# A change to a kernel

A Trainium2 kernel in raw Bass. Each change is traced through the code before it is run; then its result is given, and at the end why.

## The inputs

From the reference program:

~~~python
D_MODEL = 1024
BATCH = 1
SEQ = 512
DEPTH = 2
CHUNK = 64
N_META = 16
D_FF = 2816
N_BRANCH = 3
BRANCH_W = 512
RW_HEADS = 8
RW_HEAD = 64
RW_LORA_W = 64
RW_LORA_A = 64
RW_LORA_G = 128
RW_COLS = 3 * BRANCH_W + RW_LORA_W + RW_LORA_A + RW_LORA_G
RW_GN_EPS = 64e-5
ML_HEADS = 4
ML_HEAD = 128
ML_CONV = 4
ML_CHUNK = 64
ML_COLS = 4 * BRANCH_W + 2 * ML_HEADS
DSA_HEADS = 8
DSA_HEAD = 64
DSA_LATENT = 128
IDX_HEADS = 8
IDX_HEAD = 64
TOPK_MAX = 256
QBLOCK = 128
DSA_COLS = BRANCH_W + DSA_LATENT + IDX_HEADS * IDX_HEAD + IDX_HEAD + IDX_HEADS
GATE_COLS = N_BRANCH * D_MODEL
N_IN = RW_COLS + ML_COLS + DSA_COLS + GATE_COLS
NORM_EPS = 1e-6
kernel_name = "hybrid_rwkv7_mlstm_dsa_macaron_encoder"
_drawn_inputs = setup_inputs
def setup_inputs(seed: int = 0) -> dict:
    key = jax.random.key(seed)
    ks = iter(jax.random.split(key, 32))
    f32 = jnp.float32
    def nrm(shape, scale):
        return jax.random.normal(next(ks), shape, f32) * scale
    return {
        "x": nrm((BATCH, SEQ, D_MODEL), 1.0),
        "meta_tokens": nrm((N_META, D_MODEL), 1.0),
        "norm_gain": 1.0 + nrm((DEPTH, 6, D_MODEL), 0.02),
        "ffn_w_in": nrm((DEPTH, 2, D_MODEL, 2 * D_FF), D_MODEL ** -0.5),
        "ffn_w_out": nrm((DEPTH, 2, D_FF, D_MODEL), D_FF ** -0.5),
        "w_in": nrm((DEPTH, D_MODEL, N_IN), D_MODEL ** -0.5),
        "rw_mu": jax.random.uniform(next(ks), (DEPTH, RW_COLS), f32),
        "rw_w0": jnp.linspace(-6.5, -1.5, BRANCH_W, dtype=f32) + nrm((DEPTH, BRANCH_W), 0.1),
        "rw_w_up": nrm((DEPTH, RW_LORA_W, BRANCH_W), RW_LORA_W ** -0.5),
        "rw_a0": nrm((DEPTH, BRANCH_W), 0.1),
        "rw_a_up": nrm((DEPTH, RW_LORA_A, BRANCH_W), RW_LORA_A ** -0.5),
        "rw_g_up": nrm((DEPTH, RW_LORA_G, BRANCH_W), RW_LORA_G ** -0.5),
        "rw_k_k": 0.85 + nrm((DEPTH, BRANCH_W), 0.02),
        "rw_k_a": 1.0 + nrm((DEPTH, BRANCH_W), 0.02),
        "rw_r_k": nrm((DEPTH, RW_HEADS, RW_HEAD), 0.1),
        "rw_gn_gain": 1.0 + nrm((DEPTH, BRANCH_W), 0.02),
        "rw_gn_bias": nrm((DEPTH, BRANCH_W), 0.02),
        "ml_conv_w": nrm((DEPTH, ML_CONV, 2 * BRANCH_W), ML_CONV ** -0.5),
        "ml_conv_b": nrm((DEPTH, 2 * BRANCH_W), 0.02),
        "ml_i_bias": nrm((DEPTH, ML_HEADS), 0.1),
        "ml_f_bias": jnp.linspace(3.0, 6.0, ML_HEADS, dtype=f32) + nrm((DEPTH, ML_HEADS), 0.1),
        "ml_norm_gain": 1.0 + nrm((DEPTH, BRANCH_W), 0.02),
        "dsa_kv_norm": 1.0 + nrm((DEPTH, DSA_LATENT), 0.02),
        "dsa_w_uk": nrm((DEPTH, DSA_HEADS, DSA_HEAD, DSA_LATENT), DSA_HEAD ** -0.5),
        "dsa_w_uv": nrm((DEPTH, DSA_HEADS, DSA_LATENT, DSA_HEAD), DSA_LATENT ** -0.5),
        "w_branch": nrm((DEPTH, N_BRANCH, BRANCH_W, D_MODEL), BRANCH_W ** -0.5),
        "w_out": nrm((DEPTH, D_MODEL, D_MODEL), D_MODEL ** -0.5),
    }
def setup_inputs(seed=0):
    import zlib
    import numpy as np
    out = dict(_drawn_inputs(seed))
    spreads = {}
    factors = {'rw_k_k': 3.073,
     'rw_gn_gain': 2.938,
     'ml_conv_b': 2.812,
     'ml_i_bias': 64.0,
     'ml_norm_gain': 2.836,
     'dsa_kv_norm': 3.766}
    for name, (base, spread) in spreads.items():
        noise = np.random.default_rng([zlib.crc32(name.encode()), seed]).standard_normal(out[name].shape)
        drawn = base * np.exp(spread * noise) if base else spread * noise
        out[name] = __import__('jax').numpy.asarray(drawn.astype(out[name].dtype))
    for name, factor in factors.items():
        out[name] = (out[name] * factor).astype(out[name].dtype)
    return out
~~~

## The kernel

This version passes the check below. Parts that the changes do not touch are left out, as marked.

~~~python
import math
from contextlib import ExitStack
import numpy as np
import concourse.bass as bass
from concourse import mybir
F32 = mybir.dt.float32
F32R = mybir.dt.float32r
ALU = mybir.AluOpType
ACT = mybir.ActivationFunctionType
AX = mybir.AxisListType.X
ds = bass.ds
P = 128
D_MODEL, SEQ, N_META, DEPTH, D_FF = 1024, 512, 16, 2, 2816
T = SEQ + N_META
H2 = T // 2
KD = D_MODEL // P
# ... lines 17 to 23 left out
N_IN = C_GATE + 3 * D_MODEL
EPS = 1e-6
# ... lines 26 to 34 left out
    0, 48, 80, 88, 102, 106, 110, 114, 118, 122, 126, 130, 134)
G_END = 135
T_R, T_K, T_V, T_WA, T_G = 0, 4, 8, 12, 13
T_MQ, T_MK, T_MV, T_MO = 14, 18, 22, 26
# ... lines 39 to 44 stand in the diff
    def __init__(self, t0):
        self.t0 = t0
        self.a, self.n = (2, H2) if t0 == 0 else (1, T - t0)
    def span(self, a):
# ... lines 49 to 52 left out
class Chain:
    def __init__(self, eng, s):
        self.eng, self.s, self.n, self.base = eng, s, 0, 0
    def __call__(self, ins):
        self.n += 1
        ins.then_inc(self.s, 1)
# ... lines 59 to 66 left out
def build_program(nc, x, meta_tokens, norm_gain, ffn_w_in, ffn_w_out, w_in, rw_mu, rw_w0, rw_w_up,
# ... lines 68 to 71 left out
    with ctx:
# ... lines 73 to 77 left out
        def S(name):
            if name not in named:
                if len(named) == len(signals):
                    signals.append(sem(f"signal{len(signals)}"))
                named[name] = signals[len(named)]
            return named[name]
# ... lines 84 to 86 left out
        PS = ctx.enter_context(nc.psum_tensor("PS", [P, 8, 512], F32))
        h = sb(ctx, "h", [P, KD, T])
        fo = sb(ctx, "fo", [P, KD, T])
        uh = sb(ctx, "u_high", [P, KD, T], F32R)
        ul = sb(ctx, "u_low", [P, KD, T], F32R)
        ssq = nc.alloc_sbuf_tensor_at("ssq", [P, 3, T], F32, offset=nc.sbuf_base - 3 * T * 4)
        ident = sb(ctx, "ident", [P, P])
        ones = sb(ctx, "ones", [P, P])
# ... lines 95 to 101 left out
        dve_own, act_own, pool_own, pe_own = sem("dve_own"), sem("act_own"), sem("pool_own"), sem("pe_own")
# ... lines 103 to 109 left out
        def exact(dst, wh, wl, xh, xl, first, final):
            nc.tensor.matmul(dst, wh, xh, start=first, stop=False)
# ... lines 112 to 121 left out
        def token_sums(src, weights, nw):
            for m in range(4):
                for j, (t0, n) in enumerate(ST_):
                    c = 4 * nw * j + nw * m
                    last = nc.tensor.matmul(PS[0:n, 0, c:c + nw], src(m)[:, t0:t0 + n], weights, start=True, stop=True)
            return last
        def token_sums_out(rq, nw, a, b, op0, op1):
            c = 4 * nw * (len(ST_) - 1)
            n = ST_[-1][1]
            nc.vector.tensor_scalar(rq[:, 0:c], PS[:, 0, 0:c], a, b, op0, op1)
            return nc.vector.tensor_scalar(rq[0:n, c:c + 4 * nw], PS[0:n, 0, c:c + 4 * nw], a, b, op0, op1)
        def token_spread(lhs, m):
# ... lines 134 to 139 stand in the diff
            return ap.rearrange("p (a n) -> p a n", a=2)
        class Params:
            def __init__(self, st):
                self.pa = sb(st, "pa", [P, P])
                self.pb = sb(st, "pb", [P, P])
            def load(self, sp, l):
# ... lines 146 to 152 left out
                for src in (rw_mu, rw_w0, rw_a0, rw_k_k, rw_k_a, None, rw_gn_gain, rw_gn_bias,
                            ml_norm_gain, dsa_kv_norm):
                    if src is None:
# ... lines 156 to 159 left out
                    n = src.shape[-1] // P
                    sp.dma_start(pb[at:at + n, :], src[ds(l, 1)].rearrange("a (k p) -> (a k) p", p=P)
# ... lines 162 to 164 left out
            def turn(self, pe, bank):
                pe.wait_ge(S("params_come"), 13 * 16)
                nc.tensor.transpose(bank[:, 0:G_MU], self.pa[0:G_MU, :], ident[0:G_MU, 0:G_MU])
                n = G_END - G_MU
                nc.tensor.transpose(bank[:, G_MU:G_END], self.pb[0:n, :], ident[0:n, 0:n]
                                    ).then_inc(S("params_turned"), 1)
            def out(self, v, bank):
                v.wait_ge(S("params_turned"), 1)
                nc.vector.tensor_copy(prm[:], bank[:, 0:G_END]).then_inc(S("params"), 1)
        def phase_start(st):
            xt = sb(st, "xt", [P, 5, D_MODEL])
            firstp = Params(st)
            with nc.Block() as block:
# ... lines 178 to 183 left out
                @block.gpsimd
                def _(g):
                    own = Chain(g, pool_own)
                    own(g.memset(ident[:], 0.0))
# ... lines 188 to 194 stand in the diff
                        own(g.tensor_copy(eye2[b:b + 64, :], ident[b:b + 64, b:b + 64]))
                    own(g.memset(pairmask[:], 1.0))
                    for b in (0, 64):
                        v = pairmask[b:b + 64]
# ... lines 199 to 205 left out
                    for kind, (value, step, base) in enumerate(
# ... lines 207 to 216 left out
                def _(pe):
                    pe.wait_ge(S("ident"), 1)
                    for j, (t0, n) in enumerate(QT):
                        pe.wait_ge(S(f"tokens_come{j}"), 16)
                        for q in range(2):
                            if j >= 4:
                                pe.wait_ge(S("h_out"), 2 * (j - 4) + q + 1)
                            for f in range(4):
                                c = (4 * q + f) * P
                                last = nc.tensor.transpose(PS[:, 2 * (j % 4) + q, f * P:f * P + n],
                                                           xt[0:n, j, c:c + P], ident[0:n, 0:n])
# ... lines 228 to 233 stand in the diff
                    nc.vector.memset(ssq[:], 0.0).then_inc(dve_own, 1)
                    for j, (t0, n) in enumerate(QT):
                        for q in range(2):
                            v.wait_ge(S("turned"), 2 * j + q + 1)
                            nc.vector.tensor_copy(h[:, 4 * q:4 * q + 4, t0:t0 + n], PS[:, 2 * (j % 4) + q].rearrange(
                                "p (f n) -> p f n", n=P)[:, :, 0:n]).then_inc(S("h_out"), 1)
                    firstp.out(v, PS[:, 2])
        class Lead:
            def __init__(self, st, ring, pre, banks, later):
# ... lines 243 to 249 stand in the diff
                return prm[:, self.pre + k:self.pre + k + 1]
            def root(self, act, x):
                act.wait_ge(S("recip"), x + 1)
                nc.scalar.activation(self.rq[:, x], self.rq[:, x], ACT.Sqrt).then_inc(S("rsqrt"), 1)
            def scalar(self, act, between=None):
                nc.scalar.activation(self.rq[:, 0], ones[:, 0:8], ACT.Sqrt).then_inc(S("table"), 1)
# ... lines 256 to 260 left out
                for k in range(KD):
                    act.wait_ge(S("h_new"), k + 1)
                    if self.later:
                        nc.scalar.activation(uh[:, k], h[:, k], ACT.Copy, scale=self.gain(k)).then_inc(S("u_high"), 1)
                    if k >= 2:
                        act.wait_ge(S("h_summed"), k - 1)
                    nc.scalar.activation(self.ring[k % 2], h[:, k], ACT.Square).then_inc(S("squares"), 1)
# ... lines 268 to 272 left out
                else:
                    self.root(act, 1)
                    for k in range(KD):
                        act.wait_ge(S("normed"), k + 1)
# ... lines 277 to 287 stand in the diff
                    last = nc.tensor.matmul(self.spread[:, t0:t0 + n],
                                            self.rq[0:n, x, j:j + 1].broadcast_to([n, P]), ident[0:n, 0:n],
                                            start=True, stop=True)
                last.then_inc(S("spread"), 1)
            def occupy(self, pe, count):
# ... lines 293 to 307 stand in the diff
                    last = nc.tensor.matmul(self.wide_sums[:, a], ones[:], self.ring[k % 2][:, a * H2:(a + 1) * H2],
                                            start=k == 0, stop=k == KD - 1)
                last.then_inc(S("h_summed"), 1)
            def factor(self, v, own, x):
# ... lines 312 to 319 stand in the diff
                own = Chain(v, S("norm_own"))
                v.wait_ge(S("table"), 1)
                own(nc.vector.memset(self.rq[:], 1.0))
                v.wait_ge(S("summed"), 1)
                self.factor(v, own, 0)
                v.wait_ge(S("spread"), 1)
                def low(k):
                    v.wait_ge(S("u_high"), k + 1)
                    nc.vector.scalar_tensor_tensor(out=ul[:, k], in0=h[:, k], scalar=self.gain(k),
                                                   in1=uh[:, k].bitcast(F32), op0=ALU.mult, op1=ALU.subtract
# ... lines 330 to 338 stand in the diff
                    low(KD - 1)
                v.wait_ge(S("h_summed"), KD)
                if self.later:
                    own(nc.vector.tensor_scalar(halves(rs[:]), self.wide_sums, 1.0 / D_MODEL, EPS, ALU.mult, ALU.add))
# ... lines 343 to 347 left out
                def subtract(k):
                    v.wait_ge(S("u_high"), k + 1)
                    nc.vector.tensor_tensor(ul[:, k], self.ring[k % 4], uh[:, k].bitcast(F32), ALU.subtract
                                            ).then_inc(S("u_low"), 1)
                for k in range(KD):
                    if k >= 4:
                        v.wait_ge(S("u_low"), k - 3)
                    nc.vector.scalar_tensor_tensor(out=self.ring[k % 4], in0=h[:, k], scalar=self.gain(k),
# ... lines 356 to 360 left out
        def phase_post_norm(st):
            lead = Lead(st, None, None, (4, 6, 0), False)
            with nc.Block() as block:
                @block.scalar
                def _(act):
                    lead.scalar(act)
                @block.tensor
                def _(pe):
                    lead.tensor_post(pe)
                @block.vector
                def _(v):
                    lead.vector(v)
        class Out:
# ... lines 374 to 379 left out
            def put(self, act, m, ready):
# ... lines 381 to 385 left out
                if m >= 2:
                    act.wait_ge(S("added"), max(1, m - 2))
                nc.scalar.activation(cut.of(ssq[:, m % 2]), ps, ACT.Square).then_inc(S("out_squares"), 1)
                nc.scalar.activation(cut.of(fo[:, m]), ps, ACT.Copy, scale=self.gs[:, m:m + 1]
                                     ).then_inc(S("out_put"), 1)
            def add(self, v):
                for m in range(1, KD - 1):
                    v.wait_ge(S("out_squares"), m + 1)
                    if m == 1 and self.cut.t0:
                        nc.vector.memset(ssq[:, 1:3, 0:self.cut.t0], 0.0)
                    if m > 1:
                        v.wait_ge(S("added"), m - 1)
                    t = slice(self.cut.t0, T)
                    nc.vector.tensor_tensor(ssq[:, 2, t], ssq[:, 2, t] if m > 1 else ssq[:, 0, t], ssq[:, m % 2, t],
                                            ALU.add).then_inc(S("added"), 1)
        def phase_ffn(hh, hl, l, which, pre, gain, cut):
            with ExitStack() as st:
# ... lines 403 to 412 left out
                first = [(t, k0) for k0 in (0, 4) for t in range(2)] + [(t, k0) for t in (2, 3) for k0 in (0, 4)]
                out = Out(st, gain, 0.5, S("unit_done"), cut)
                lead = Lead(st, [hid[:, 0], hid[:, 1]], pre, (4, 6, 0), True)
                nextp = Params(st) if which and l + 1 < DEPTH else None
                with nc.Block() as block:
                    @block.sync
                    def _(sp):
                        def load(n, r, src):
                            sp.wait_ge(S("split"), n + 1)
                            sp.sem_inc(S("asked"), 1)
                            sp.dma_start(W[:, r, 0:src.shape[1]], src).then_inc(landed[r], 16)
                        sp.sem_inc(S("split"), R)
                        for n, (t, k0) in enumerate(first):
                            load(n, n % R, wi[:, k0:k0 + 4, t // 2 * P + t % 2 * D_FF:t // 2 * P + t % 2 * D_FF + P])
                        if nextp:
                            nextp.load(sp, l + 1)
# ... lines 429 to 449 left out
                    def _(pe):
# ... lines 451 to 464 left out
                        lead.tensor_post(pe)
                        for k in range(KD):
# ... lines 467 to 472 left out
                            lead.tensor_square(pe, k)
# ... lines 474 to 480 left out
                        for u in range(NOUT):
                            m, (k0, nk) = u // len(PARTS), PARTS[u % len(PARTS)]
                            pe.wait_ge(S("split"), NIN + u + 1 + R)
                            if k0 == 0:
                                if m < 4:
                                    pe.wait_ge(dve_evac, 2 * KF + m + 1)
                                else:
                                    pe.wait_ge(S("out_put"), m - 3)
# ... lines 489 to 493 left out
                                    last = exact(PS[:, 2 * (m % 4) + a, 0:cut.n], WH[:, u % R, k - k0], WL[:, u % R, k - k0],
                                                 hh[:, k, half], hl[:, k, half], k == 0, k == KF - 1)
                            last.then_inc(S("unit_done"), 1)
# ... lines 497 to 505 stand in the diff
                            act.wait_ge(landed[r], 16 * turn + 16)
                            act.wait_ge(S("unit_done"), n + 1)
                            act.sem_inc(S("act_passed"), 1)
                            nc.scalar.activation(WH[:, r, 0:nk], W[:, r, 0:nk], ACT.Copy).then_inc(S("high"), 1)
# ... lines 510 to 515 left out
                        lead.scalar(act, first_high)
# ... lines 517 to 535 left out
                    def _(v):
                        lead.vector(v)
# ... lines 538 to 563 left out
                        out.add(v)
                        if nextp:
                            v.wait_ge(S("gs"), 1)
                            nextp.out(v, PS[:, 0])
# ... lines 568 to 571 left out
        def phase_merge(gates, vg, y_of, mh, ml, ring, l, gain, cut, st):
            R = 4
            W, WH, WL = ring
# ... lines 575 to 590 left out
            at_unit = {u: i for i, u in enumerate(units)}
# ... lines 592 to 596 left out
            with nc.Block() as block:
                @block.sync
                def _(sp):
                    for u, (kind, s, m, k0) in enumerate(units):
# ... lines 601 to 604 left out
                        src = (wb[:, 4 * s:4 * s + 4, m * P:(m + 1) * P] if kind == "b" else
                               wo[:, k0:k0 + 4, m * P:(m + 1) * P] if kind == "o" else
                               wv[:, k0:k0 + 4, C_GATE + s * D_MODEL + m * P:C_GATE + s * D_MODEL + (m + 1) * P])
                        sp.dma_start(W[:, u % R], src).then_inc(landed[u % R], 16)
# ... lines 609 to 650 left out
                def _(pe):
                    for u, (kind, s, m, k0) in enumerate(units):
# ... lines 653 to 663 left out
                        else:
                            if k0 == 0:
# ... lines 666 to 669 left out
                                else:
                                    pe.wait_ge(S("out_put"), m - 3)
                            dst, x, high_, low_, nk = PS[:, 2 * (m % 4):2 * (m % 4) + cut.a, 0:cut.n], k0, mh, ml, KD
                        for j in range(4):
                            if kind == "b" and m == 0:
                                pe.wait_ge(S("y_low"), 4 * s + j + 1)
                            if kind == "o" and m == 0:
                                pe.wait_ge(S("mixture"), k0 + j + 1)
                            for a in range(cut.a):
                                half = cut.span(a)
# ... lines 680 to 687 stand in the diff
                    own = Chain(v, dve_own)
                    tt = nc.vector.tensor_tensor
                    def y_low(s):
                        for k in range(4):
# ... lines 692 to 699 left out
                    for s in (1, 2):
                        y_low(s)
                        for m in range(KD):
# ... lines 703 to 713 left out
                            own(tt(x, x, part[:, q % 2, cut.t0:T], ALU.add))
# ... lines 715 to 717 left out
                    out.add(v)
        def phase_end(st):
            ot = sb(st, "ot", [P, 4, D_MODEL])
# ... lines 721 to 745 left out
        def phase_rwkv(pj, pj_dsa, tok, y_of, l, st):
            s1, s2, s3, s4 = (sb(st, f"rw_s{i}", [P, 4, T]) for i in range(4))
            gup = sb(st, "gup", [P, BW])
            rq = sb(st, "rw_rq", [P, 8 * len(ST_)])
# ... lines 750 to 753 left out
            wide = sb(early, "wide", [P, 4, len(ST_), P])
            def widen(wide, name):
                for m in range(4):
                    nc.vector.tensor_copy(
                        wide[:, m].rearrange("p j (b n) -> p j b n", b=2),
                        rq[:].rearrange("p (j c) -> p j c", c=8)[:, :, 2 * m:2 * m + 2].unsqueeze(3)
                        .broadcast_to([P, len(ST_), 2, 64])).then_inc(S(name), 1)
# ... lines 761 to 773 left out
            raw = fo[:, 0:4]
            RAW = 4
            lead = Lead(early, [s4[:, i] for i in range(4)], G_NORM + 2 * KD, (0, 2, 1), False)
# ... lines 777 to 794 left out
            with nc.Block() as block:
                @block.sync
                def _(sp):
                    for u in range(dense.RING):
                        dense.load(sp, u)
                    for dst, src in ((lora[0:64], rw_w_up), (lora[64:P], rw_a_up), (gup[:], rw_g_up)):
                        sp.dma_start(dst, src[ds(l, 1)].rearrange("a k n -> (a k) n")).then_inc(loaded, 16)
# ... lines 802 to 814 left out
                def _(v):
                    own = Chain(v, dve_own)
                    nc.vector.tensor_scalar(omm[:], prm[:, G_MU:G_MU + 14], -1.0, 1.0, ALU.mult, ALU.add
                                            ).then_inc(S("omm"), 1)
                    own(nc.vector.tensor_scalar(omka[:], prm[:, G_KA:G_KA + 4], -1.0, 1.0, ALU.mult, ALU.add))
                    lead.vector(v)
                    own(nc.vector.memset(rq[:], 1.0))
                    def mix(i):
                        t = ORDER[i]
                        v.wait_ge(S("d_out"), i + 1)
                        own(nc.vector.scalar_tensor_tensor(
                            out=pj[:, t, 1:T], in0=raw[:, i % RAW, 0:T - 1], scalar=col(G_MU, t), in1=pj[:, t, 1:T],
                            op0=ALU.mult, op1=ALU.add))
# ... lines 828 to 837 left out
                    own(nc.vector.tensor_tensor_scan(fl(s2[:]), fl(s3[:]), fl(s1[:]), 0.0, ALU.mult, ALU.add))
# ... lines 839 to 842 left out
                    own(token_sums_out(rq, 2, 1e-24, 0.0, ALU.max, ALU.add))
                    nc.vector.reciprocal(rq[:], rq[:]).then_inc(S("kappa_recip"), 1)
# ... lines 845 to 853 left out
                    for m in range(4):
                        own(nc.vector.tensor_scalar(s4[:, m], a_[:, m], col(G_KA, m), omka[:, m:m + 1],
                                                    ALU.mult, ALU.add))
# ... lines 857 to 873 left out
                def _(act):
# ... lines 875 to 880 left out
                    def decay(dst, src, scale):
                        nc.scalar.activation(dst, src, ACT.Exp, scale=scale).then_inc(S("decays"), 1)
                    act.wait_ge(S("omm"), 1)
                    lead.scalar(act, lambda act, k: dense.after(act, 0 if k is None else 4, False)
# ... lines 885 to 922 left out
                    nc.scalar.activation(rq[:], rq[:], ACT.Sqrt).then_inc(S("kappa_rsqrt"), 1)
# ... lines 924 to 931 left out
                def _(pe):
# ... lines 933 to 940 left out
                    def spread_out(m):
# ... lines 942 to 944 left out
                        for j, (t0, n) in enumerate(ST_):
# ... lines 946 to 950 left out
                    lead.tensor_post(pe)
                    for k in range(KD):
                        lead.tensor_square(pe, k)
                    lead.spread_out(pe, 1)
                    lead.occupy(pe, 8)
# ... lines 956 to 976 left out
                    for j, (t0, n) in enumerate(QT):
# ... lines 978 to 1007 left out
            with nc.Block() as block:
                @block.vector
                def _(v):
                    own = Chain(v, dve_own)
                    tt = nc.vector.tensor_tensor
                    def add_inputs(p, c):
# ... lines 1014 to 1016 left out
                        tt(state[:], sps, nn[:, c], ALU.add).then_inc(S("state"), 1)
                    nc.vector.memset(state[:], 0.0).then_inc(S("state"), 1)
                    for g in range(NG):
# ... lines 1020 to 1027 left out
                        own(tt(za[:], sg[:, s, :, 0], eye2[:].unsqueeze(1).broadcast_to([P, GC, 64]), ALU.add))
# ... lines 1029 to 1035 left out
                        own(tt(zb[:], zps, za[:], ALU.add))
# ... lines 1037 to 1040 left out
                        tt(za[:], zps, zb[:], ALU.add).then_inc(S("powers"), 1)
                        v.wait_ge(S("last_factor"), g + 1)
                        tt(zb[:], zps, za[:], ALU.add).then_inc(S("inverse"), 1)
# ... lines 1044 to 1052 left out
                        for c in range(GC):
                            tt(qp[:, c].rearrange("p (a t) -> p a t", a=4), zps[:, c].rearrange("p (a t) -> p a t", a=4),
                               tokens(r_, g, c), ALU.add)
                        v.wait_ge(S("decayed"), GC * (g + 1))
                        own(tt(mm[:].rearrange("p c a n -> p c (a n)"), mm[:].rearrange("p c a n -> p c (a n)"),
                               PS[:, 0:GC, 0:256], ALU.add))
# ... lines 1059 to 1062 left out
                def _(act):
                    copy = lambda dst, src: nc.scalar.activation(dst, src, ACT.Copy)
# ... lines 1065 to 1098 left out
                def _(pe):
                    def both(dst, lhs, rhs, start=True, stop=True):
                        for sl in PAR:
                            last = nc.tensor.matmul(dst(sl), lhs(sl), rhs(sl), start=start, stop=stop,
                                                    skip_group_check=True)
# ... lines 1104 to 1119 left out
                    for g in range(NG):
# ... lines 1121 to 1134 left out
                        for c in range(GC):
                            whole = lambda t, sl: t[sl, GC * g + c].rearrange("p a t -> p (a t)")
                            for k, src in enumerate((p_c, v_c, bt_c, ct_c)):
                                last = both(lambda sl: tps[sl, c, k], lambda sl: whole(src, sl), lambda sl: eye2[sl])
# ... lines 1139 to 1196 left out
            with nc.Block() as block:
# ... lines 1198 to 1201 left out
                def _(v):
                    own = Chain(v, dve_own)
# ... lines 1204 to 1216 left out
                    def joined(m):
                        v.wait_ge(S("scaled"), m + 1)
                        v.wait_ge(S("bonus_out"), m + 1)
                        stt(out=y[:, m], in0=y[:, m], scalar=col(G_GG, m), in1=s1[:, m], op0=ALU.mult, op1=ALU.add
                            ).then_inc(S("joined"), 1)
                    def gated(m):
                        v.wait_ge(S("joined"), m + 1)
                        v.wait_ge(S("gates"), m + 1)
                        stt(out=halves(y[:, m]), in0=halves(y[:, m]), scalar=col(G_GB, m), in1=pair(G_PAIR[m]),
                            op0=ALU.add, op1=ALU.mult).then_inc(S("gated"), 1)
                    bonus_terms(0)
                    for m in range(4):
                        v.wait_ge(S("sum_y"), m + 1)
                        stt(out=halves(y[:, m]), in0=pair(m), scalar=-1.0 / 64, in1=halves(y[:, m]),
                            op0=ALU.mult, op1=ALU.add).then_inc(S("centred"), 1)
# ... lines 1232 to 1235 left out
                    own(token_sums_out(rq, 2, 1.0 / 64, GN_EPS, ALU.mult, ALU.add))
                    nc.vector.reciprocal(rq[:], rq[:]).then_inc(S("var_recip"), 1)
# ... lines 1238 to 1249 left out
                def _(act):
# ... lines 1251 to 1254 left out
                    nc.scalar.activation(rq[:], rq[:], ACT.Sqrt).then_inc(S("var_rsqrt"), 1)
                @block.tensor
                def _(pe):
                    def sums(src, weights, q, name):
                        for a in range(2):
                            last = nc.tensor.matmul(pair(q)[:, a], weights, src[:, a * H2:(a + 1) * H2],
                                                    start=True, stop=True)
                        last.then_inc(S(name), 1)
                    def squares(m):
                        pe.wait_ge(S("y_squares"), m + 1)
                        for j, (t0, n) in enumerate(ST_):
# ... lines 1266 to 1269 left out
                    def bonus(m):
                        pe.wait_ge(S("bonus_terms"), m + 1)
                        sums(s2[:, m], half_ones[:], B_PAIR[m], "bonus")
                    def spread_out(m):
                        for j, (t0, n) in enumerate(ST_):
                            for b in range(2):
                                c = 8 * j + 2 * m + b
                                last = nc.tensor.matmul(spread(S_PAIR[m])[64 * b:64 * b + 64, t0:t0 + n],
                                                        rq[0:n, c:c + 1].broadcast_to([n, 64]), ident[0:n, 0:n],
                                                        start=True, stop=True)
                        last.then_inc(S("var_spread"), 1)
                    def gates(m):
                        sums(pj[:, T_G], gup[:, m * P:(m + 1) * P], G_PAIR[m], "gates")
                    for m in range(4):
                        sums(y[:, m], half_ones[:], m, "sum_y")
# ... lines 1285 to 1304 left out
        class Dense:
            UK, RING = 4, 3
            def __init__(self, st, wv, columns, put, banks, pair=False, ring=None, ahead=(), cut=WHOLE):
                if ring:
                    self.W, self.WH, self.WL = ring
# ... lines 1310 to 1317 left out
                self.bank = [banks[t % len(banks)] for t in range(self.tiles)]
                self.freed = [max([x + 1 for x in range(t) if self.bank[x] == self.bank[t]], default=0)
# ... lines 1320 to 1361 left out
            def product(self, u, j):
                r, (t, k0) = u % self.RING, self.order[u]
                k = k0 + j
                bank = self.bank[t]
                m = sum(n for _, _, n in self.columns[t])
                for a in range(self.cut.a):
                    half = self.cut.span(a)
                    last = exact(PS[0:m, bank + a, 0:self.cut.n], self.WH[:, r, j, 0:m], self.WL[:, r, j, 0:m],
# ... lines 1370 to 1391 left out
            def after(self, act, given, whole=True, upto=None):
                while whole and KD * (self.emptied + 1) <= given:
                    t = self.emptied
                    act.wait_ge(S("d_unit"), self.per * (t + 1))
                    bank = self.bank[t]
                    self.put(act, t, PS[:, bank:bank + self.cut.a, 0:self.cut.n]).then_inc(S("d_out"), 1)
# ... lines 1398 to 1401 left out
        def phase_dsa(pj, tok, of_ml, y_of, l, st):
# ... lines 1403 to 1419 left out
            NQ = len(QT)
# ... lines 1421 to 1438 left out
            with nc.Block() as block:
# ... lines 1440 to 1449 left out
                def _(pe):
                    def index(j, hd):
                        t0, n = QT[j + 1]
# ... lines 1453 to 1461 left out
                    def logits(j, hd):
                        t0, n = QT[j]
# ... lines 1464 to 1472 left out
                    def turn(j, hd):
                        n = QT[j][1]
# ... lines 1475 to 1478 left out
                        for m in list(range(1, j + 1)) + [0]:
                            if m == 0 and j == NQ - 1:
                                pe.wait_ge(S("y"), e // 2)
                            k0, kn = QT[m]
# ... lines 1483 to 1485 left out
                    def values(j, a):
                        n = QT[j][1]
# ... lines 1488 to 1491 left out
                        for m in range(j + 1):
                            k0, kn = QT[m]
                            for b in range(2):
                                hd = 2 * a + b
                                last = nc.tensor.matmul(PS[64 * b:64 * b + 64, 5, 0:n], vh[0:kn, m, 64 * hd:64 * hd + 64],
                                                        pt[0:kn, b, m, 0:n], start=m == 0, stop=m == j,
                                                        skip_group_check=True)
                        last.then_inc(S("value_made"), 1)
                    pe.wait_ge(S("ckv_squares"), 1)
                    for a in range(2):
                        last = nc.tensor.matmul(PS[:, a, 0:H2], ones[:], sq[:, a * H2:(a + 1) * H2],
# ... lines 1503 to 1517 left out
                    for j, (t0, n) in enumerate(QT):
# ... lines 1519 to 1524 left out
                    for j, (t0, n) in enumerate(QT):
# ... lines 1526 to 1545 left out
                def _(act):
                    def relus(j, hd):
                        s, q = j * H + hd, hd % 2
                        n1, nk1 = QT[j + 1][1], sum(QT[j + 1])
# ... lines 1550 to 1554 left out
                    def exponentials(j, hd):
                        n, nk = QT[j][1], sum(QT[j])
# ... lines 1557 to 1561 left out
                    def probabilities(j, hd):
                        n, nk = QT[j][1], sum(QT[j])
# ... lines 1564 to 1568 left out
                    def turned_out(j, hd):
                        n = QT[j][1]
# ... lines 1571 to 1580 left out
                    def values_out(j, a):
                        t0, n = QT[j]
# ... lines 1583 to 1595 left out
                    for j, (t0, n) in enumerate(QT):
# ... lines 1597 to 1625 left out
                def _(v):
                    own = Chain(v, dve_own)
                    assert TOPK == 16 * H
                    def scores(j):
                        n, nk = QT[j][1], sum(QT[j])
                        for hd in range(H):
# ... lines 1632 to 1636 left out
                            else:
                                own(nc.vector.scalar_tensor_tensor(
                                    out=score[0:n, 0:nk], in0=relu[0:n, q, 0:nk], scalar=wi[0:n, j, hd:hd + 1],
                                    in1=score[0:n, 0:nk], op0=ALU.mult, op1=ALU.add))
                            v.sem_inc(S("scored"), 1)
                        own(nc.vector.memset(score[0:64, nk - 64:nk], FILL))
                    def select(j):
                        n, nk = QT[j][1], sum(QT[j])
# ... lines 1645 to 1647 left out
                    own(nc.vector.tensor_scalar(halves(rs[:]), PS[:, 0:2, 0:H2], 1.0 / P, EPS, ALU.mult, ALU.add))
# ... lines 1649 to 1653 left out
                    for j, (t0, n) in enumerate(QT):
                        own(nc.vector.tensor_scalar(wi[0:n, j], tok[0:n, j, 0:H], 512.0 ** -0.5, None, ALU.mult))
                    own(nc.vector.memset(bias[:, 0, 0:N_META], 0.0))
                    for j, (t0, n) in enumerate(QT):
# ... lines 1658 to 1660 left out
                    for j, (t0, n) in enumerate(QT):
# ... lines 1662 to 1665 left out
                        def maxima(hd):
# ... lines 1667 to 1671 left out
                            own(nc.vector.tensor_tensor_reduce(
                                out=lg[0:n, q, 0:nk], in0=flat(2 * (hd % 2))[0:n, 0:nk], in1=bias[0:n, j % 2, 0:nk],
                                scale=1.0, scalar=TAKEN, op0=ALU.add, op1=ALU.max, accum_out=stat[0:n, q, 0:1]))
# ... lines 1675 to 1696 left out
                        if more:
                            nk1 = sum(QT[j + 1])
# ... lines 1699 to 1702 left out
        def phase_mlstm(pj, vg, tok, gates, y_of, ring, l, cut, st):
            H = 4
            MQ, MK, MO = 0, 4, 8
            NS = len(ST_)
# ... lines 1707 to 1713 left out
            one4 = ones[0:4, 0:1].broadcast_to([4, T])
# ... lines 1715 to 1719 left out
            den, floor = (sb(st, n, [P, 4 * len(ST_)]) for n in ("den", "floor"))
            hq = cv[:, MQ:MQ + 4]
            rq = sb(st, "ml_rq", [P, 4 * len(ST_)])
# ... lines 1723 to 1726 left out
            dense = Dense(st, w_in[ds(l, 1)].rearrange("a (k p) n -> p (a k) n", p=P),
                          [((0, C_GATE + P * (EARLY + t), P),) for t in range(KD)], put, (6, 2, 6, 2, 6, 2, 6, 6), ring=ring, ahead=branch_blocks(l)[0:4], cut=cut)
# ... lines 1729 to 1735 left out
            sums = lambda hd: PS[:, out_bank(hd), 64:64 + 4 * NS]
# ... lines 1737 to 1741 left out
            rest = ST_[-1][1]
            def spans(j0):
                return ((0, P), (P, T)) if j0 == 0 else ((j0, T),)
            with nc.Block() as block:
                @block.sync
                def _(sp):
                    for c, src in enumerate((ml_i_bias, ml_f_bias)):
                        sp.dma_start(ibf[:, c:c + 1], src[ds(l, 1)].rearrange("a h -> h a")).then_inc(loaded, 16)
# ... lines 1750 to 1752 left out
                def _(pe):
                    def scores(e):
                        hd, i = steps[e]
                        s0, n = ST_[i]
# ... lines 1757 to 1764 left out
                    def values(e):
                        hd, i = steps[e]
                        s0, n = ST_[i]
# ... lines 1768 to 1772 left out
                        for j0, j1 in spans(s0):
                            last = nc.tensor.matmul(
                                shifted(out_bank(hd))[:, j0:j1], vt[0:n, i, hd * P:(hd + 1) * P], ss[0:n, e % 2, j0:j1],
                                start=i == 0, stop=i == NS - 1 or j1 == P, skip_group_check=True)
                        last.then_inc(S("summed"), 1)
                    def column_sums(dst, src, hd, name):
                        for j, (t0, n) in enumerate(ST_):
                            last = nc.tensor.matmul(dst[0:n, 4 * j + hd:4 * j + hd + 1], src[:, t0:t0 + n],
                                                    ones[:, 0:1], start=True, stop=True, skip_group_check=True)
                        last.then_inc(S(name), 1)
                    def weight_sums(hd):
                        pe.wait_ge(S("weights"), NS * (hd + 1))
                        column_sums(sums(hd), weights, hd, "weight_sums")
                    def square_sums(hd):
                        pe.wait_ge(S("h_squares"), hd + 1)
                        column_sums(hsums(hd), hq[:, hd], hd, "h_sums")
                    def occupy(bank, count):
                        for _ in range(count):
                            nc.tensor.matmul(PS[:, bank, 2 * P:3 * P], ones[:], ones[:], start=True, stop=True,
                                             skip_group_check=True)
                    def spread_factor(hd):
                        pe.wait_ge(S("factor"), hd + 1)
                        for j, (t0, n) in enumerate(ST_):
                            last = nc.tensor.matmul(flat(H_SPREAD[hd])[:, t0:t0 + n],
                                                    rq[0:n, 4 * j + hd:4 * j + hd + 1].broadcast_to([n, P]),
# ... lines 1798 to 1871 left out
                def _(v):
# ... lines 1873 to 1970 left out
                    for e, (hd, i) in enumerate(steps):
# ... lines 1972 to 1976 left out
                        if e >= 2:
                            v.wait_ge(S("summed"), e - 1)
# ... lines 1979 to 2002 left out
                def _(act):
# ... lines 2004 to 2039 left out
                    def sums_out(hd):
                        act.wait_ge(S("summed"), NS * (hd + 1))
# ... lines 2042 to 2072 left out
        for l in range(DEPTH):
# ... lines 2074 to 2080 left out
            with ExitStack() as outer:
# ... lines 2082 to 2085 left out
                with ExitStack() as late:
# ... lines 2087 to 2101 left out
                    ring = tuple(sb(outer, n, [P, 4, 4, P], dt)
# ... lines 2103 to 2133 left out
~~~

## The check

Each version is built for the chip and then run in the instruction-level simulator with its race detector on. The run must end, and the outputs must be finite and agree with the reference within bounds. A version can fail by a data race, a semaphore race, a deadlock, NaN or inf, wrong values, a read of memory that it has not written, or a refusal by the build. The simulator fills memory that was never written with NaN and refuses most reads of bytes that still belong to an earlier tile.

## Change 1, to the kernel above

~~~diff
--- before.py
+++ after.py
@@ -39,6 +39,7 @@
 T_DQ, T_CKV, T_QI = 30, 34, 35
 NPROJ = 39
 EARLY = 4
+POST_BANK = 4
 QT = [(0, N_META)] + [(N_META + P * j, P) for j in range(SEQ // P)]
 ST_ = [(s, min(P, T - s)) for s in range(0, T, P)]
 class Cut:
@@ -134,6 +135,15 @@
             for j, (t0, n) in enumerate(ST_):
                 last = nc.tensor.matmul(spread(m)[:, t0:t0 + n], lhs(j)[0:n], ident[0:n, 0:n], start=True, stop=True)
             return last
+        def token_square_sums(bank, src, first, last):
+            for j, (t0, n) in enumerate(ST_):
+                ins = nc.tensor.matmul(PS[0:n, bank, 64 * j:64 * j + 1], src[:, t0:t0 + n], ones[:, 0:1],
+                                       start=first and j == 0, stop=last, skip_group_check=True)
+            return ins
+        def early_sums(pe):
+            pe.wait_ge(S("out_put"), KD - 1)
+            pe.wait_ge(S("added"), KD - 2)
+            token_square_sums(POST_BANK, ssq[:, 2], True, False)
         def spread(m):
             return PS[:, 2 * m:2 * m + 2].rearrange("p a n -> p (a n)")[:, 0:T]
         def halves(ap):
@@ -188,7 +198,7 @@
                     own(g.affine_select(out=ident[:], in_=ident[:], compare_op=ALU.not_equal, fill=1.0,
                                         base=0, pattern=[[-1, P]], channel_multiplier=1))
                     g.sem_inc(S("ident"), 1)
-                    g.memset(ones[:], 1.0)
+                    g.memset(ones[:], 1.0).then_inc(S("ones_set"), 1)
                     own(g.memset(half_ones[:], 0.0))
                     for b in (0, 64):
                         own(g.memset(half_ones[b:b + 64, b:b + 64], 1.0))
@@ -228,6 +238,10 @@
                             last.then_inc(S("turned"), 1)
                     pe.wait_ge(S("h_out"), 4)
                     firstp.turn(pe, PS[:, 2])
+                    pe.wait_ge(dve_own, 2)
+                    pe.wait_ge(S("ones_set"), 1)
+                    pe.wait_ge(S("h_out"), 2 * len(QT))
+                    token_square_sums(POST_BANK, ssq[:, 2], True, False)
                 @block.vector
                 def _(v):
                     nc.vector.memset(fo[:], 0.0).then_inc(dve_own, 1)
@@ -243,7 +257,7 @@
                 self.ring, self.pre, self.later = ring, pre, later
                 self.rq = sb(st, "rq", [P, 2, 8])
                 self.idle = PS[:, banks[2], 0:P]
-                self.sums = PS[:, banks[0]]
+                self.bank = banks[0]
                 self.wide_sums = PS[:, banks[0]:banks[0] + 2, 0:H2]
                 self.spread = PS[:, banks[1]:banks[1] + 2].rearrange("p a n -> p (a n)")[:, 0:T]
             def gain(self, k):
@@ -277,11 +291,6 @@
                         nc.scalar.activation(uh[:, k], self.ring[k % 4], ACT.Copy).then_inc(S("u_high"), 1)
                         if between:
                             between(act, k)
-            def column_sums(self, src, first, last):
-                for j, (t0, n) in enumerate(ST_):
-                    ins = nc.tensor.matmul(self.sums[0:n, 64 * j:64 * j + 64], src[:, t0:t0 + n], ones[:, 0:64],
-                                           start=first and j == 0, stop=last, skip_group_check=True)
-                return ins
             def spread_out(self, pe, x):
                 pe.wait_ge(S("rsqrt"), x + 1)
                 for j, (t0, n) in enumerate(ST_):
@@ -293,15 +302,14 @@
                 for _ in range(count):
                     nc.tensor.matmul(self.idle, ones[:], ones[:], start=True, stop=True)
             def tensor_post(self, pe):
-                self.column_sums(ssq[:, 2], True, False)
-                self.column_sums(ssq[:, 1], False, True).then_inc(S("summed"), 1)
+                token_square_sums(POST_BANK, ssq[:, 1], False, True).then_inc(S("summed"), 1)
                 self.occupy(pe, 4)
                 self.spread_out(pe, 0)
                 self.occupy(pe, 12 if self.later else 8 if self.pre is not None else 0)
             def tensor_square(self, pe, k):
                 pe.wait_ge(S("squares"), k + 1)
                 if not self.later:
-                    self.column_sums(self.ring[k % 2], k == 0, k == KD - 1).then_inc(S("h_summed"), 1)
+                    token_square_sums(self.bank, self.ring[k % 2], k == 0, k == KD - 1).then_inc(S("h_summed"), 1)
                     self.occupy(pe, 1 if k < KD - 1 else 4)
                     return
                 for a in range(2):
@@ -312,8 +320,9 @@
                 full = len(ST_) - 1
                 m = ST_[full][1]
                 rq = self.rq[:, x]
-                nc.vector.tensor_scalar(rq[:, 0:full], self.sums[:, 0:64 * full:64], 1.0 / D_MODEL, EPS, ALU.mult, ALU.add)
-                own(nc.vector.tensor_scalar(rq[0:m, full:full + 1], self.sums[0:m, 64 * full:64 * full + 1], 1.0 / D_MODEL,
+                sums = PS[:, self.bank if x else POST_BANK]
+                nc.vector.tensor_scalar(rq[:, 0:full], sums[:, 0:64 * full:64], 1.0 / D_MODEL, EPS, ALU.mult, ALU.add)
+                own(nc.vector.tensor_scalar(rq[0:m, full:full + 1], sums[0:m, 64 * full:64 * full + 1], 1.0 / D_MODEL,
                                             EPS, ALU.mult, ALU.add))
                 nc.vector.reciprocal(rq, rq).then_inc(S("recip"), 1)
             def vector(self, v):
@@ -330,9 +339,9 @@
                                                    ).then_inc(S("u_low"), 1)
                 for k in range(KD):
                     own(nc.vector.tensor_tensor(fo[:, k], fo[:, k], self.spread, ALU.mult))
-                    nc.vector.tensor_tensor(h[:, k], h[:, k], fo[:, k], ALU.add).then_inc(S("h_new"), 1)
                     if self.later and k:
                         low(k - 1)
+                    nc.vector.tensor_tensor(h[:, k], h[:, k], fo[:, k], ALU.add).then_inc(S("h_new"), 1)
                 if self.pre is None:
                     return
                 if self.later:
@@ -497,9 +506,8 @@
                         if nextp:
                             pe.wait_ge(S("out_put"), KD - 3)
                             nextp.turn(pe, PS[:, 0])
-                        else:
-                            pe.wait_ge(S("out_put"), KD - 3)
-                            lead.occupy(pe, 7)
+                        early_sums(pe)
+                        lead.occupy(pe, 5)
                     @block.scalar
                     def _(act):
                         def high(n, turn, r, nk):
@@ -680,8 +688,8 @@
                                 last = exact(dst[:, a], WH[:, u % R, j], WL[:, u % R, j], high_[:, x + j, half],
                                              low_[:, x + j, half], x + j == 0, x + j == nk - 1)
                         last.then_inc(done, 1)
-                    pe.wait_ge(S("out_put"), KD - 3)
-                    for _ in range(7):
+                    early_sums(pe)
+                    for _ in range(5):
                         nc.tensor.matmul(PS[:, 0, 0:P], ones[:], ones[:], start=True, stop=True)
                 @block.vector
                 def _(v):
~~~

### Trace

1. The diff, hunk by hunk.
 - `POST_BANK = 4`, a constant.
 - New `token_square_sums` (one-column matmuls at columns 64*j) and `early_sums` (waits on `out_put` and `added`, then sums `ssq[:, 2]` into bank 4).
 - Pool `ones` memset gains `ones_set`.
 - `phase_start` PE: waits `dve_own` 2, `ones_set` 1, `h_out` 10, then sums into bank 4.
 - `Lead.__init__`: `self.sums` becomes `self.bank`.
 - `column_sums` removed.
 - `tensor_post` keeps only the `ssq[:, 1]` half; `tensor_square` uses `self.bank`.
 - `factor` picks the bank by `x`.
 - `vector`: `low(k - 1)` moves ahead of the `h` add.
 - `phase_ffn` PE tail: the `else` goes; `early_sums` and `lead.occupy(pe, 5)` run always.
 - `phase_merge` tail: `early_sums`, then 5 filler matmuls in bank 0.

2. Shapes of `token_square_sums`. T=528, so `ST_` has five entries, four of n=128 and one of n=16. Outputs are `PS[0:n, 4, 64*j:64*j+1]`, columns 0, 64, 128, 192, 256, below 512. The stationary `src[:, t0:t0+n]` and moving `ones[:, 0:1]` are F32 in SBUF with 128 partitions. `factor` reads columns `0:256:64`, which gives 0, 64, 128, 192, on all partitions, then column 256 on 16. Every element read is written.

3. Does the accumulation survive the split across blocks? The first call has start=True at j=0 only, over 128 partitions. The Trainium skill's PSUM page says such a matmul clears the bits of the whole bank on every quadrant written, and a later matmul without it overwrites where clear and adds where set. So j=1..4 overwrite, and the second call with first=False adds `ssq[:, 1]`. The bits persist between blocks. This holds while nothing else starts a group in bank 4; the PE lines before `tensor_post` in the next phases are left out.

4. `phase_start`. Transposes use banks 2*(j%4)+q; bank 4 belongs to j=2, q=0. The copies increment `h_out` ten times for five j, and `2 * len(QT)` is 10, so every bank is evacuated. `dve_own` 2 needs both the `fo` and `ssq` memsets, and these are the two increments printed. `ones` is covered by `ones_set`. `ssq[:, 2]` and `ssq[:, 1]` are zero there. This closes.

5. `early_sums` bounds. In `Out.add`, m runs 1..6. At m=1 slot 2 becomes slot 0 + slot 1; at m=3 it adds slot 1; at m=6 it adds slot 0 and `added` becomes 6 = KD-2. Slot 2 then holds m=0..6, and m=7 goes to slot 1, read later by `tensor_post`. With a cut, the memset of `ssq[:, 1:3, 0:t0]` precedes the first add on the same DVE FIFO, followed by further adds before `added` 6. The sum reads finished data.

6. Bank 4 at the end of the FFN. Output tile m uses banks 2*(m%4) and the next: m=6 uses 4 and 5, m=7 uses 6 and 7. `out_put` 7 means m=6's Copy finished, and its Square came earlier on ACT's FIFO. All units of m=7 are issued before. Bank 4 is therefore free when the sums write it. The merge has the same bank formula and the same waits.

7. Moved `low(k - 1)`: can it deadlock? At k=1 it waits `u_high` 1, which ACT produces after `h_new` 1, given in trip 0. At k=4 it waits `u_high` 4, needing `h_new` 4, and on ACT the Square of k=2 ahead of it waits `h_summed` 1, produced from `squares` 1. At k=7 it waits `u_high` 7, needing `h_new` 7, given in trip 6. No wait needs the add that now follows. The add of `h[:, k]` still follows `own` on `fo[:, k]`. No cycle.

8. `factor` and `self.bank`. For x=0 the bank is 4; for x=1 only the non-later Lead, in rwkv with banks (0, 2, 1), uses bank 0. In the FFN, `wide_sums` starts in banks 4 and 5 at k=0, after `squares` 1, which follows `h_new` 1, which follows the factor read. This is ordered.

9. The FFN tail. The old code was `if nextp: ... nextp.turn(pe, PS[:, 0])` and `else: ... lead.occupy(pe, 7)`. The new code issues `nextp.turn(pe, PS[:, 0])`, `early_sums(pe)`, `lead.occupy(pe, 5)` in a row. Which bank does occupy write? `self.idle = PS[:, banks[2], 0:P]`, and this Lead has banks (4, 6, 0), so it is `PS[:, 0, 0:128]`. `turn` put its results in `bank[:, 0:G_MU]` and `bank[:, G_MU:G_END]` of the same bank, columns 0..134. `nextp` exists for l=0, which=1, since l+1 = 1 < 2.

10. Is the reader done before occupy writes? The reader is DVE: after `out.add(v)` come `v.wait_ge(S("gs"), 1)` and `nextp.out(v, PS[:, 0])`, which waits `params_turned` 1 and copies `bank[:, 0:G_END]` into `prm`. The copy increments `params`. On PE, `early_sums` waits `out_put` 7 and `added` 6. The sixth `added` is raised by the last add, ahead of the copy on DVE, so it says nothing about the copy. `occupy` contains no wait, and `params` is not waited for by PE in the printed tail. `params_turned` fires on the second transpose, before the filler matmuls, so it does not order them after or before the copy either.

11. Effect with numbers. After `added` reaches 6, DVE goes to the copy of bank 0 while PE issues five small sums and then five 128-column matmuls into bank 0, all 128 partitions. These are a PE write and a DVE read of the same bytes in columns 0..127, with nothing between them. The skill's PSUM page says that PE writing and VectorE reading one bank and quadrant together is a collision. If occupy lands first, `prm` receives 128.0 (ones times ones over 128 rows) in columns 0..127 in place of layer 1's parameters.

12. The merge tail's five fillers also write bank 0, but no parameter transpose is there; m=4's reads of bank 0 are over by `out_put` 7. Harmless.

13. Weighing: the sums, the bank 4 handover and the moved `low` hold on the printed lines. The unconditional `occupy` over the bank holding the turned parameters is unordered against the DVE copy on every schedule. The race detector should report it before wrong values reach the comparison, so a data race is expected.

Verdict before the run: it fails with a data race (chance of passing: 4 in 100).

### Result

The version failed with a data race.

~~~text
PsumBankConflict: PSUM bank conflict (core 0): DVE READ(PS) and the earlier PE WRITE(PS) both use PSUM bank 0, partitions 0-31, and nothing orders them: the earlier instruction is PE instruction #13511 and engine DVE is only synchronized with PE instructions through #13501.
Prior Instruction I-17490 :  PE Matmult out=[dt.float32@PS_set:[[4096, 128], [1, 128]]] in=[dt.float32@ones_1_set:[[128, 128], [1, 128]], dt.float32@ones_1_set:[[128, 128], [1, 128]]] start_tensor_calc=True stop_tensor_calc=True tile_size=(128, 128) tile_position=(0, 0) 
Current Instruction I-18017 : DVE TensorCopy wait:S[signal15]>=1 out=[dt.float32@prm_1_set:[[135, 128], [1, 135]]] in=[dt.float32@PS_set:[[4096, 128], [1, 135]]]  update:S[signal29]++1
~~~

## Trying a fix

Steps 9 to 11 found this fault. The DVE TensorCopy into `prm`, waiting for signal15, is `nextp.out`; PE instruction #13511, `ones` by `ones` into bank 0, is a filler from `lead.occupy(pe, 5)`, beyond DVE's synchronized #13501. A phase with `nextp` must issue no fillers there.

~~~diff
--- before.py
+++ after.py
@@ -508,5 +508,6 @@
                             nextp.turn(pe, PS[:, 0])
                         early_sums(pe)
-                        lead.occupy(pe, 5)
+                        if not nextp:
+                            lead.occupy(pe, 5)
                     @block.scalar
                     def _(act):
~~~

With `nextp`, PE writes nothing to bank 0 after the two transposes, so `params_turned` orders the DVE copy after the bank's last write in the phase. The early sums stay in both cases and use bank 4, freed by `out_put` 7. No semaphore count changes and no wait is added. The remaining risk is a second fault hidden by the first, chiefly a left-out line that starts a group in bank 4 between the early sums and `tensor_post`; the printed lines show none. Chance of passing: 89 in 100.

The patched version passed the check.

The run confirms that the patched version passes; it was not run on a chip. The patch cures the fault and gives up only the five fillers in the FFN with `nextp`; the early sums stay. "A phase with `nextp` must issue no fillers there" is too strong: fillers that waited for `params` would be ordered after the copy, and fillers in a free bank would not meet it. The merge's fillers in bank 0 need no mending.

## Why change 1 failed

The deciding rule comes from the message: two engines use one PSUM bank on the same partitions, and nothing orders them. Before the change the fillers stood in the `else` of `if nextp:`, so they never ran beside the copy. A chip could be harmed too (not run): the Trainium skill's PSUM page makes a TensorE write against a VectorE read of one bank and quadrant a collision, and a filler landing before the copy would leave 128.0 in place of the parameters in columns 0 to 127.

The trace in hindsight. The verdict's forecast of a data race was right. Steps 9 and 10 decided it, and they hold. Step 3 left open the PE lines before `tensor_post`, which are not printed. The patched version keeps the split sums in bank 4 and passed, so the check found no fault in that split, in the bank 4 handover of steps 4 to 6, or in the moved `low(k - 1)` of step 7; no run tested any of them alone. The 128.0 of step 11 follows from the code, but was not seen in a run.

To carry over. When a change adds or moves a matmul, a filler included, or lets it run in a branch that used to exclude it, resolve the bank and the partitions it writes. Then check that a chain of waits, in either direction, orders it against every access that another engine makes to that bank on the same quadrants.
